# A change to a kernel

A Trainium2 kernel in Tile. Each change is traced through the code before it is run; then its result is given, and at the end why.

## The inputs

From the reference program:

~~~python
D_MODEL = 1024
BATCH = 1
SEQ = 256
DEPTH = 2
GRID_W = 64
CTX_LEN = 256
D_MIX = D_MODEL
HEAD_DIM = 64
ATT_W = D_MIX // 2
N_HEADS = ATT_W // HEAD_DIM
N_KV_HEADS = 2
GQA_GROUP = N_HEADS // N_KV_HEADS
KV_W = N_KV_HEADS * HEAD_DIM
CONV_W = D_MIX // 4
FOUR_W = D_MIX - ATT_W - CONV_W
FOUR_HEADS = 4
FOUR_HEAD_DIM = FOUR_W // FOUR_HEADS
CONV_K = 31
WINDOW = 128
BLOCK = 128
ROPE_BASE = 10000.0
EPS = 1e-6
NEG_INF = -1e30
SPLITS = (ATT_W, KV_W, KV_W, ATT_W, CONV_W, CONV_W, CONV_W, FOUR_W, FOUR_W)
IN_W = ATT_W + 2 * KV_W + ATT_W + 3 * CONV_W + 2 * FOUR_W
DEPTH_2 = 1
ROPE_THETA = 10000.0
RMS_EPS = 1e-6
Q_BLOCK = 128
A_HEADS = 8
A_KV_HEADS = 2
IDX_HEADS = 4
IDX_DIM = 64
TOPK_MAX = 256
B_PATTERNS = ((128, 1), (512, 4), (2048, 16))
B_N_GROUPS = 3
B_HEADS = 8
MEM_LEN = 256
M_HEADS = 4
M_HEAD_DIM = 128
BRANCH_WIDTH = 512
N_BRANCHES = 3
MOE_GROUPS = 4
EXPERTS_PER_GROUP = 4
N_EXPERTS = 16
MOE_TOPK = 2
EXPERT_HIDDEN = 512
IN_WIDTH = 6212
def setup_inputs(seed=0):
    out = dict(first_inputs(seed))
    for name, value in second_inputs(seed + 1).items():
        if name != "x":
            out[name + "_2"] = value
    return out
def setup_inputs(seed=0):
    import zlib
    import numpy as np
    out = dict(_drawn_inputs(seed))
    spreads = {}
    factors = {'attn_sink': 8.0,
     'conv_b': 3.333,
     'conv_ln_g': 4.75,
     'conv_ln_b': 3.989,
     'b_four': 4.503,
     'g_mem_2': 8.0,
     'b_gate_2': 2.725,
     'b_group_2': 29.84,
     'b_sub_2': 43.792,
     'g_final_2': 7.774,
     'g_ffn_2': 6.942}
    for name, (base, spread) in spreads.items():
        noise = np.random.default_rng([zlib.crc32(name.encode()), seed]).standard_normal(out[name].shape)
        drawn = base * np.exp(spread * noise) if base else spread * noise
        out[name] = jnp.asarray(drawn.astype(out[name].dtype))
    for name, factor in factors.items():
        out[name] = (out[name] * factor).astype(out[name].dtype)
    return out
~~~

## The kernel

This version passes the check below. Parts that the changes do not touch are left out, as marked.

~~~python
# ... lines 1 to 4 stand in the diff
import concourse.tile as tile
from concourse import mybir
F32 = mybir.dt.float32
F32R = mybir.dt.float32r
I32 = mybir.dt.int32
AF = mybir.ActivationFunctionType
OP = mybir.AluOpType
AX = mybir.AxisListType.X
PSUM = bass.MemoryType.PSUM
D = 1024
S = 256
KT = 8
CONV_K = 31
NEG = -1e30
EPS = 1e-6
CAP = 64
NE = 16
def _chunks(w, width, kt=None):
    k, c = w.shape
    return np.ascontiguousarray(
        w.reshape(k // 128, 128, c // width, width).transpose(2, 1, 0, 3)).reshape(c // width, 128, -1)
def _kchunks(w, kper, width):
    k, c = w.shape
    a = w.reshape(k // (128 * kper), kper, 128, c // width, width).transpose(3, 0, 2, 1, 4)
    return np.ascontiguousarray(a).reshape(c // width, k // (128 * kper), 128, -1)
def _fm(a):
    t, c = a.shape
    return np.ascontiguousarray(a.T.reshape(c // 128, 128, t).transpose(1, 0, 2))
def _col(v):
    return np.ascontiguousarray(v.reshape(-1, 128).T)
# ... lines 35 to 40 left out
def _half(cols):
    return cols.reshape(-1, 64)[:, _HALF].reshape(-1)
# ... lines 43 to 46 left out
def _shape_consts():
# ... lines 48 to 53 left out
    pos = np.where((p < 32)[:, None], (t // 64)[None, :], (t % 64)[None, :]).astype(np.float32)
    ang = (pos * fr[p % 16][:, None]).astype(np.float32).astype(f8)
    sg = np.where((p % 32) < 16, -1.0, 1.0)[:, None]
# ... lines 57 to 60 left out
    sg = np.where(d < 32, -1.0, 1.0)[:, None]
# ... lines 62 to 65 left out
    for qb in range(2):
        band.append(np.where(np.abs(q + 128 * qb - k) <= 128, 0.0, NEG))
        caus.append(np.where(k <= q + 128 * qb, 0.0, NEG))
        r = q + 128 * qb - k
        for w, dl in ((128, 1), (512, 4), (2048, 16)):
            m = np.where((r >= 0) & (r % dl == 0) & (r <= w), 0.0, NEG)
            dil.append(m[:, :128 * (qb + 1)])
    strict = (np.arange(128)[:, None] < np.arange(128)[None, :]).astype(np.float32)
    two = np.concatenate([np.eye(64), np.eye(64)], 0)
    comb = np.zeros((128, 2))
    comb[[0, 2], 0] = 1.0
# ... lines 77 to 88 stand in the diff
        for n, a in ps.items():
            lay[n] = (nm, off, a.shape[1])
            off += a.shape[1]
        c[nm] = (np.ascontiguousarray(np.concatenate([np.asarray(a, np.float32) for a in ps.values()], 1)), lay)
    a = np.arange(64)
    w = 2 * np.pi * np.outer(a, a) / 64
    z = np.zeros((64, 64))
    cd, sd = np.cos(w) / 8, np.sin(w) / 8
    cdb = np.concatenate([np.block([[cd, z], [z, cd]]), np.block([[-sd, z], [z, -sd]])], 1)
    a = np.arange(256)
    w = 2 * np.pi * (np.outer(a, a) % 256) / 256
    cn = np.concatenate([np.cos(w) / 16, np.sin(w) / 16], 1).reshape(2, 128, 512).transpose(1, 0, 2).reshape(128, 1024)
    full = np.concatenate([cdb, cn], 1).astype(np.float32)
    hi = _hi(full)
    lo = _hi((np.concatenate([cdb, cn], 1) - hi.astype(f8)).astype(np.float32))
    c["dft"] = np.ascontiguousarray(np.stack([hi, lo]))
    return c
def _lay(i):
    g = {k: np.asarray(v) for k, v in i.items()}
    a = {}
    a["xT"] = _fm(g["x"][0])
    a["cT"] = _fm(g["ctx"][0])
    a["mT"] = _fm(g["mem_2"][0])
    a["cc"] = np.ascontiguousarray(np.stack([_col(g["c"][0]), _col(g["c_ctx"])], 2)).reshape(128, 16)
    hp = _heads_pairs(8)
    order = np.concatenate([np.arange(1024, 2048), np.arange(0, 1024), np.arange(2048, 3072)])
    a["ada"] = np.stack([_kchunks(np.ascontiguousarray(w[:, order]), 2, 512) for w in g["w_ada"]])
    q, k, v, ga, ca, cb, gc, fu, gf = np.split(np.arange(2560), np.cumsum([512, 128, 128, 512, 256, 256, 256, 256])[:8])
    order = np.concatenate([k, v, q[hp], cb, ca, fu, ga[hp], gc, gf])
    a["win"] = np.stack([_chunks(np.ascontiguousarray(w[:, order]), 128) for w in g["w_in"]])
    rows = np.concatenate([hp, np.arange(512, 1024)])
# ... lines 120 to 122 left out
    aq, ak, av, iq, ik, iw, bq, bk, bv, mq = np.split(
        np.arange(6212), np.cumsum([512, 128, 128, 256, 64, 4, 1536, 1536, 1536, 512])[:9])
    ikp = _half(ik)
    o1 = [_half(iq), np.concatenate([ikp, ikp]), _half(ak), _half(aq)[_heads_pairs(8)], mq]
    for hb in range(2):
        for arr in (bq, bk):
            for gi in range(3):
                o1.append(_half(arr[gi * 512 + hb * 256:gi * 512 + hb * 256 + 256]))
    a["w2in"] = _chunks(np.ascontiguousarray(w2[:, np.concatenate(o1)]), 128)
    o1 = [bv[gi * 512 + hb * 256:gi * 512 + hb * 256 + 256] for hb in range(2) for gi in range(3)]
    a["w2bv"] = _kchunks(np.ascontiguousarray(w2[:, np.concatenate(o1)]), 4, 256)
    a["w2av"] = _kchunks(np.ascontiguousarray(w2[:, np.concatenate([av, iw])]), 4, 132)[0]
# ... lines 135 to 169 left out
def build(tc, I, out, C, KC):
    nc = tc.nc
    V, A, T, G = nc.vector, nc.scalar, nc.tensor, nc.gpsimd
# ... lines 173 to 175 left out
def _build(ctx, tc, nc, V, A, T, G, I, out, C, KC):
    const = ctx.enter_context(tc.tile_pool(name="const", bufs=1))
    wpool = ctx.enter_context(tc.tile_pool(name="weights", bufs=2))
    small = ctx.enter_context(tc.tile_pool(name="small", bufs=4))
    def act(o, i, f=AF.Copy, **kw):
        return A.activation(o, i, f, **kw)
    def tt(o, a, b, op):
        return V.tensor_tensor(o, a, b, op=op)
    def split(h, l, src):
        act(h, src)
        tt(l, src, h, OP.subtract)
    def mm(ps, l, r, first=True, last=True):
        T.matmul(ps, l, r, start=first, stop=last)
    def mm3(ps, a, b, first=True, last=True):
# ... lines 190 to 193 left out
    def wload(src, k, lo=None, hi=None, raw=None, pair=None):
        n = src.shape[-1]
        if raw is None:
            raw = wpool.tile([128, 1024], F32, name="wraw", bufs=4)
            nc.sync.dma_start(raw[:, :n], src)
        h, l = pair or (wpool.tile([128, 1024], F32R, name=t, bufs=3) for t in ("whi", "wlo"))
        nload[0] += 1
        if hi is None:
            act(h[:, :n], raw[:, :n])
        else:
            hi.tensor_copy(h[:, :n], raw[:, :n])
        (lo or (G if nload[0] % 3 == 0 else V)).tensor_tensor(l[:, :n], raw[:, :n], h[:, :n], op=OP.subtract)
        return tuple(x[:, :n].rearrange("p (k c) -> p k c", k=k) for x in (h, l))
# ... lines 207 to 209 left out
    G.dma_start(cols, I["cols"])
    tables = {}
    def table(pool, n, eng=G, after=None):
        tables[n] = pool.tile([128, I[n].shape[1]], F32, name=n)
        if after is not None:
            V.tensor_copy(tables[n][:, 0:1], after)
        eng.dma_start(tables[n], I[n])
    def K(n):
        t, o, w = KC[n]
        return tables[t][:, o:o + w]
    table(const, "kc0")
    def col(n, j=0):
        o, w = C[n]
        return cols[:, o + j:o + j + 1]
    def colw(n, j, w):
        o, _ = C[n]
        return cols[:, o + j:o + j + w]
    ident, ones = K("ident"), K("ones")
    fgm = const.tile([128, KT], F32, name="fgm")
    tt(fgm, colw("fg", 0, 8), colw("gmix", 0, 8), OP.mult)
    r12 = const.tile([128, 2, 2], F32, name="r12")
    rm = const.tile([128, 2, 2], F32, name="rm")
    def rsqrt_cols(ps, n, scale, eps, out=None):
        v = small.tile([128, 8], F32, name="rs_v")
        y = small.tile([128, 8], F32, name="rs_y")
        a = small.tile([128, 8], F32, name="rs_a")
        v, y, a = v[:, :n], y[:, :n], a[:, :n]
        V.tensor_scalar(v, ps, scale, eps, op0=OP.mult, op1=OP.add)
        V.tensor_scalar(y.bitcast(I32), v.bitcast(I32), -0.5, 1597463007.0, op0=OP.mult, op1=OP.add)
        V.tensor_scalar(v, v, -0.5, None, op0=OP.mult)
        for k in range(3):
            for i in range(n):
                c = slice(i, i + 1)
                V.scalar_tensor_tensor(a[:, c], y[:, c], v[:, c], y[:, c], op0=OP.mult, op1=OP.mult)
            o = out if out is not None and k == 2 else y
            V.scalar_tensor_tensor(o, a, 1.5, y, op0=OP.add, op1=OP.mult)
        return o
    def sumsq(ps, src, nk, nt, sqv, rhs=None):
        st = max(1, nk // 4)
        for k in range(0, nk, st):
            act(sqv[:, k:k + st], src[:, k:k + st], AF.Square)
        for t in range(nt):
            for k in range(nk):
                r = ones[:, 0:1] if rhs is None else rhs(k)
                mm(ps[:, t], sqv[:, k, t * 128:t * 128 + 128], r, k == 0, k == nk - 1)
# ... lines 255 to 267 stand in the diff
        r = rsqrt_cols(ps[:, :2], 2, 1.0 / D, EPS)
        pb = pp.tile([128, 512], F32, name="s", bufs=2)
        bcast(pb, r, 2)
        return pb[:, :256]
    def rope(o, ps, cos, sin, work, n):
        sh = work.tile([128, 2, 256], F32, name="rp_s", bufs=1)[:, :n]
        t1 = work.tile([128, 2, 256], F32, name="rp_t", bufs=1)[:, :n]
        mask = [(i + 16) % 32 for i in range(32)]
        cb = cos[:, None, :].to_broadcast([128, n, 256])
        sb = sin[:, None, :].to_broadcast([128, n, 256])
        V.stream_shuffle(sh, ps, mask)
        tt(t1, ps, cb, OP.mult)
        tt(sh, sh, sb, OP.mult)
        tt(o, t1, sh, OP.add)
    def scores_softmax(pp, ap, q, ks, mask, sink, scale, rscale=None):
        p = ap.tile([128, sum(k[0].shape[-1] for k in ks)], F32, name="p", bufs=pbufs[0])
        m = small.tile([128, 8], F32, name="sm")
        off, banks = 0, []
        for i, k in enumerate(ks):
            n = k[0].shape[-1]
            if not banks or banks[-1][1] + n > 512:
                banks.append([pp.tile([128, 512], F32, name="s", bufs=2), 0, off])
# ... lines 290 to 293 left out
        for i, (ps, n, o) in enumerate(banks):
            if mask is not None:
                V.tensor_tensor_reduce(out=p[:, o:o + n], in0=ps[:, :n], in1=mask[:, o:o + n], scale=1.0,
                                       scalar=-3.0e38, op0=OP.add, op1=OP.max, accum_out=m[:, i:i + 1])
            else:
                V.tensor_reduce(m[:, i:i + 1], ps[:, :n], axis=AX, op=OP.max)
        nm = m[:, 2:3]
        nscale = -scale if rscale is None else rscale[1]
# ... lines 302 to 308 left out
        src = p[:, :off] if mask is not None else banks[0][0][:, :off]
        act(p[:, :off], src, AF.Exp, bias=nm, scale=scale if rscale is None else rscale[0], accum_out=l)
# ... lines 311 to 318 left out
            ps = pp.tile([128, 512], F32, name="pt", bufs=2)
# ... lines 320 to 323 left out
    def first():
        with tc.high_priority(offset=1000000):
            yield
    A_ = slice(None)
    xpool = ctx.enter_context(tc.tile_pool(name="resid", bufs=1))
    xT = xpool.tile([128, KT, 256], F32, name="xT")
    right = ctx.enter_context(ExitStack())
    mpool = right.enter_context(tc.tile_pool(name="mem", bufs=1, side="right"))
    hp = ctx.enter_context(tc.tile_pool(name="acts", bufs=1))
    blk1 = ExitStack()
    w1p = blk1.enter_context(tc.tile_pool(name="blk1", bufs=1))
    work = blk1.enter_context(tc.tile_pool(name="work1", bufs=2))
    psum = ExitStack()
    pp = psum.enter_context(tc.tile_pool(name="ps", bufs=3, space=PSUM))
# ... lines 338 to 348 left out
    act(sct, ccv, AF.Tanh, scale=0.5)
    V.scalar_tensor_tensor(sct, sct, 1.0, ccv, op0=OP.add, op1=OP.mult)
    V.tensor_scalar(sct, sct, 0.5, None, op0=OP.mult)
    split(sc4[:, :, 0:2], sc4[:, :, 2:4], sct)
    ada = [w1p.tile([128, 24, 2], F32, name=f"ada{l}") for l in range(2)]
    def qraw(n):
        return work.tile([128, 512], F32, name=n, tag="qraw", bufs=3)
    def early(src, n):
        raw = pair = None
        if n % 8 >= 4:
            raw = work.tile([128, 1024], F32, name="wraw0", tag="pt_hi" if n % 2 else "pt_lo")
            nc.sync.dma_start(raw, src)
        i = n % 7
        if i in (3, 4):
            pair = [w1p.tile([128, 1024], F32R, name="whl0", tag=t) for t in (("uf_hi", "uf_lo"), ("u", "acc"))[i - 3]]
# ... lines 364 to 366 left out
        return wload(src, 2, V if n % 2 else G, None, raw, pair)
    def ada_block(l, b, load, late=False):
        ps = pp.tile([128, 512], F32, name="mm")
        for kh in range(4):
            w = load(I["ada"][l, b, kh], 4 * b + kh)
            for k in range(2):
# ... lines 373 to 382 stand in the diff
        bb = colw("bada", 24 * l + 4 * b, 4)
# ... lines 384 to 397 stand in the diff
        gt = w1p.tile([128, KT], F32, name="adagt", bufs=3)
        V.tensor_scalar(gt, ada[l][:, 16:24, j], 0.5, None, op0=OP.mult)
        return gt
    wkeep = w1p.tile([128, 4 * CONV_K], F32, name="wkeep")
    V.tensor_scalar(wkeep, colw("convw", 0, 4 * CONV_K), 0.5, None, op0=OP.mult)
    nsink = w1p.tile([128, 16], F32, name="nsink")
# ... lines 404 to 407 left out
    def scaled(l, j, src, raw):
        pb = rms(src, work, pp)
        g = w1p.tile([128, KT], F32, name="adag", bufs=2)
        for k in range(0, KT, 4):
            V.scalar_tensor_tensor(g[:, k:k + 4], ada[l][:, k:k + 4, j], 1.0, colw("ng", 8 * l + k, 4),
                                   op0=OP.add, op1=OP.mult)
        for k in range(KT):
            V.scalar_tensor_tensor(raw(k), src[:, k], g[:, k:k + 1], pb, op0=OP.mult, op1=OP.mult)
    def shifted(l, j, raw, dst, ks):
        for k in ks:
            s = ada[l][:, 8 + k, j:j + 1]
            hh, hl = dst(k)
            act(hh, raw(k), AF.Identity, bias=s)
            V.scalar_tensor_tensor(hl, raw(k), s, hh.bitcast(F32), op0=OP.add, op1=OP.subtract)
    def modulated(l, j, src, dst):
        pb = rms(src, work, pp)
        g = w1p.tile([128, KT], F32, name="adag", bufs=2)
        V.scalar_tensor_tensor(g, ada[l][:, 0:8, j], 1.0, colw("ng", 8 * l, 8), op0=OP.add, op1=OP.mult)
        for k in range(KT):
            r = work.tile([128, 256], F32, name="nraw")
            V.scalar_tensor_tensor(r, src[:, k], g[:, k:k + 1], pb, op0=OP.mult, op1=OP.mult)
            shifted(l, j, lambda k: r, dst, [k])
    def layer(l, hs):
        NX = 512 if l == 0 else 256
        ns = NX // 256
        def proj(ch, n):
            r = []
            for t in range(2):
                w = wload(I["win"][l, 2 * ch + t], KT)
                if t == 0 or n == 512:
                    ps = pp.tile([128, 512], F32, name="mm")
                po = ps if n == 512 else ps[:, t * 256:t * 256 + 256]
                o = 0
                for h, m in hs:
# ... lines 442 to 463 left out
            ps = pp.tile([128, 512], F32, name="pt", bufs=2)
# ... lines 465 to 512 left out
        acc = w1p.tile([128, 2, 2, 256], F32, name="acc")
# ... lines 514 to 532 left out
        def conv_norm():
            yc = u.rearrange("p a b c -> p (a b c)")[:, :2 * NX].rearrange("p (c t) -> p c t", c=2)
            cen = K("cen")
            af = acc.rearrange("p c s t -> p c (s t)")
# ... lines 537 to 545 left out
            pb = pp.tile([128, 512], F32, name="s", bufs=2)
# ... lines 547 to 560 left out
        def four():
            w4 = wload(I["wfour"][l], 2)
            for s in range(ns):
                ab = []
                for t in range(2):
                    ps = pp.tile([128, 512], F32, name="mm")
# ... lines 567 to 569 left out
                    ab.append(tuple(work.tile([128, 512], F32R, name=n) for n in ("ab_hi", "ab_lo")))
                    split(ab[t][0], ab[t][1], ps)
                ps = pp.tile([128, 512], F32, name="mm")
# ... lines 573 to 579 left out
                ft = tuple(work.tile([128, 512], F32R, name=n, tag="qraw", bufs=3) for n in ("f_hi", "f_lo"))
                split(ft[0], ft[1], ps)
                ps = pp.tile([128, 512], F32, name="mm")
                for m in range(2):
# ... lines 584 to 587 left out
                    V.scalar_tensor_tensor(yo, ps[:, m * 256:m * 256 + 256], col("bfour", 2 * l + m), yo,
                                           op0=OP.add, op1=OP.mult)
        def attention(seq):
            with first():
# ... lines 592 to 595 left out
        def split_y(seq, tag):
            ys = hpair(tag)
            for i in order:
                split(ys[0][:, i], ys[1][:, i], y[:, i, seq * 256:seq * 256 + 256])
            return ys
        def project(ys, j, gt, dst, each=None):
            for i in range(KT):
                w = wload(I["wout"][l, i], KT)
                ps = pp.tile([128, 512], F32, name="mm")[:, :256]
                for n, k in enumerate(order):
                    mm3(ps, sl(w, A_, k), sl(ys, A_, k), n == 0, n == KT - 1)
                if l == 0:
                    ada_step()
                V.scalar_tensor_tensor(dst[:, i], ps, gt[:, i:i + 1], dst[:, i], op0=OP.mult, op1=OP.add)
                if each is not None:
# ... lines 611 to 625 stand in the diff
        kvm.extend((kmT, vm))
        for t in range(4):
            w = wload(I["wmk"][t], KT)
            ps = pp.tile([128, 512], F32, name="mm")
            for k in range(KT):
                mm3(ps[:, :256], sl(w, A_, k), sl(mn, A_, k), k == 0, k == KT - 1)
            act(kmT[:, t], ps[:, :256])
        for ch in range(2):
            ps = pp.tile([128, 512], F32, name="mm")
            w = [wload(I["wmv"][ch, kh], 4) for kh in range(2)]
            for t in range(2):
                for k in range(KT):
                    mm3(ps[:, t * 256:t * 256 + 256], sl(mn, A_, k, slice(t * 128, t * 128 + 128)),
                        sl(w[k // 4], A_, k % 4), k == 0, k == KT - 1)
            act(vm[:, :, ch * 256:ch * 256 + 256], ps.rearrange("p (t c) -> p t c", t=2))
# ... lines 641 to 643 left out
    for t, n in ((xT, "xT"), (cT, "cT")):
        nc.sync.dma_start(t, I[n])
    blocks = [ada_block(0, b, early, True) for b in range(4)]
    def ada_first(b):
        for i in range(4):
            next(blocks[b])
            if i == 1 and b:
                next(blocks[b - 1])
# ... lines 652 to 654 left out
    scaled(0, 0, xT, lambda k: raw[:, k, half[0]])
    scaled(0, 1, cT, lambda k: raw[:, k, half[1]])
    ada_first(3)
    for b in range(2):
        if b:
            next(blocks[3])
        for k in range(4 * b, 4 * b + 4):
            for j, c in enumerate(half):
# ... lines 663 to 666 left out
    G.dma_start(dft, I["dft"].rearrange("h p c -> p h c"))
# ... lines 668 to 684 left out
    L.project(ysx, 0, gx, xT)
    hx = hpair("hA")
    modulated(1, 0, xT, lambda k: (hx[0][:, k], hx[1][:, k]))
    L.project(ysc, 1, gc, cT)
    hc = hpair("hB")
    L = layer(1, [(hx, 256), (hc, 256)])
    modulated(1, 1, cT, lambda k: (hc[0][:, k], hc[1][:, k]))
# ... lines 692 to 708 stand in the diff
    a1 = work.tile([128, 256], F32, name="sqa", bufs=1)
    a2 = work.tile([128, 256], F32, name="nraw")
    def normed(k):
        f = fgm[:, k:k + 1]
        act(nn[0][:, k], xT[:, k], scale=f)
        V.scalar_tensor_tensor(nn[1][:, k], xT[:, k], f, nn[0][:, k].bitcast(F32), op0=OP.mult, op1=OP.subtract)
        for a, kw in ((a1, {}), (a2, {"scale": col("fg", k)})):
            sq = work.tile([128, 256], F32, name="sq", bufs=2)
            act(a if k == 0 else sq, xT[:, k], AF.Square, **kw)
            if k:
                G.tensor_tensor(a, a, sq, op=OP.add)
    def wtile(src, x, ps, nk=KT, xi=None):
        w = wload(src, nk)
        for k in range(nk):
            mm3(ps, sl(w, A_, k), sl(x, A_, k) if xi is None else xi(k), k == 0, k == nk - 1)
    def pair(src, t0, x=nn):
        ps = pp.tile([128, 512], F32, name="mm")
        for t in range(2):
            wtile(src[t0 + t], x, ps[:, t * 256:t * 256 + 256])
        return ps.rearrange("p (n t) -> p n t", n=2)
    def natural(src, x, width):
        ps = pp.tile([128, 512], F32, name="mm")
        w = [wload(src[kh], 4) for kh in range(2)]
# ... lines 732 to 736 left out
    L.project(ysx, 0, gx, xT, normed)
    piq = pair(I["w2in"], 0)
    pik = pair(I["w2in"], 2)
    ps = pp.tile([128, 512], F32, name="s", bufs=2)
    for i, a in enumerate((a1, a2)):
        for t in range(2):
            mm(ps[:, 2 * i + t:2 * i + t + 1], a[:, t * 128:t * 128 + 128], ones)
    r = rsqrt_cols(ps[:, 0:2], 2, 1.0 / D, EPS, r12[:, 0])
    r2 = small.tile([128, 8], F32, name="r2")
    tt(r2[:, 0:2], r, r, OP.mult)
    tt(r2[:, 0:2], r2[:, 0:2], ps[:, 2:4], OP.mult)
    r2 = rsqrt_cols(r2[:, 0:2], 2, 1.0 / D, EPS)
    tt(r12[:, 1], r12[:, 0], r2, OP.mult)
    rr = r12[:, 1]
    for i, f in enumerate((1.0, -1.0)):
        V.tensor_scalar(rm[:, i], rr, f * 128 ** -0.5, None, op0=OP.mult)
    blk1.close()
    npool = ctx.enter_context(tc.tile_pool(name="normed", bufs=1, reuse_waits="tile"))
    blk2 = ExitStack()
    w2p = blk2.enter_context(tc.tile_pool(name="blk2", bufs=1, reuse_waits="tile"))
    work = blk2.enter_context(tc.tile_pool(name="work2", bufs=2, reuse_waits="tile"))
    e2 = ExitStack()
    e2p = e2.enter_context(tc.tile_pool(name="early2", bufs=1, side="right", reuse_waits="tile"))
    table(e2p, "kc2")
    def residual():
        pb = pp.tile([128, 512], F32, name="mm")
# ... lines 763 to 782 left out
    pb = pp.tile([128, 512], F32, name="s", bufs=2)
# ... lines 784 to 797 left out
    ps = natural(I["w2av"], nn, 132)
# ... lines 799 to 804 left out
    def index_mask(qb):
# ... lines 806 to 824 left out
        src = sc
        for rnd in range(8):
            V.max(m8, src)
            V.match_replace(wk, m8, src, -3.0e38)
            src = wk
        mk = e2p.tile([128, 256], F32, name="dmask", bufs=2)[:, :n]
        tt(mk, wk, sc, OP.is_equal)
        V.scalar_tensor_tensor(mk, mk, NEG, caus, op0=OP.mult, op1=OP.add)
# ... lines 833 to 847 left out
    for c2 in range(2):
        mq = split_pair(pair(I["w2in"], 8 + 2 * c2), "aq", 2)
        with first():
            for jj in range(2):
                h = 2 * c2 + jj
                kh = tuple(e2p.tile([128, 256], F32R, name=n, bufs=1) for n in ("km_hi", "km_lo"))
# ... lines 854 to 888 left out
            ps = pp.tile([128, 512], F32, name="mm")
# ... lines 890 to 924 left out
    R1, H1, PF = 17, 2, 2
    mraw = right.enter_context(tc.tile_pool(name="moeraw", bufs=1, side="right", reuse_waits="tile"))
    mx = mpool.tile([128, 2, 1024], F32, name="mx", tag="cT")
    def expert_chunks():
        for e in range(NE + 1):
            if e < NE:
                for n in ("w1", "w3"):
                    for ch in range(4):
                        yield I[n][e, ch]
            if e:
                for c in range(2):
                    for kk in range(2):
                        yield I["w2"][e - 1, c, kk]
    chunks = expert_chunks()
    fetched = []
    def fetch(after=None):
        n = fetch.n % (R1 + 8)
        if after is not None and fetch.n >= R1 + 2:
            return
        fetch.n += 1
        if n < R1:
            raw = mraw.tile([128, 1024], F32, name="wraw", bufs=R1)
        elif n < R1 + 2:
            raw = mx[:, n - R1]
        elif n < R1 + 4:
            raw = xT.rearrange("p (i k) t -> p i (k t)", i=2)[:, n - R1 - 2]
        else:
            raw = wpool.tile([128, 1024], F32, name="wraw", bufs=4)
        if after is not None:
            G.tensor_copy(raw[:, 0:1], after)
        nc.sync.dma_start(raw, next(chunks))
        fetched.append(raw)
    fetch.n = 0
    mg = []
    for m in range(KT):
        gt = gts.pop(0)
        mr = work.tile([128, 2, 256], F32, name="raw")[:, 0]
        for b in range(3):
            ps = pp.tile([128, 512], F32, name="s", bufs=2)
            wtile(I["wbr"][m, b], None, ps[:, :256], 4, lambda k: sl(ys[2 * b + k // 2], A_, k % 2))
            if b == 0:
                V.scalar_tensor_tensor(mr, gt[:, b], 1.0, ps[:, :256], op0=OP.add, op1=OP.mult)
            else:
                V.scalar_tensor_tensor(gt[:, b], gt[:, b], 1.0, ps[:, :256], op0=OP.add, op1=OP.mult)
                tt(mr, mr, gt[:, b], OP.add)
        if m % 2 == 0:
            mg.append((bvt[:, 2 + m // 2 & 3, 0], bvt[:, 2 + m // 2 & 3, 1]))
        split(mg[-1][0][:, m % 2], mg[-1][1][:, m % 2], mr)
        if m + NG < KT:
            gates(m + NG)
        for _ in range(PF):
            fetch(mr[:, 0:1])
    xn = hp.tile([128, 2, 2, 1024], F32R, name="xn", tag="hB")
# ... lines 978 to 988 stand in the diff
        for b in range(2):
            T.transpose(ps[:, b * 128:b * 128 + 128], xs[:, b * 128:b * 128 + 128], ident)
        split(xn[0][:, :, k * 128:k * 128 + 128], xn[1][:, :, k * 128:k * 128 + 128],
              ps[:, :256].rearrange("p (b c) -> p b c", b=2))
        for b in range(2):
            mm(pl[b][:, :20], xT[:, k, b * 128:b * 128 + 128], wr[:, k], k == 0, k == KT - 1)
    for i in range(KT):
        ps = pp.tile([128, 512], F32, name="mm")
        wtile(I["wout2"][i], None, ps[:, :256], KT, lambda k: sl(mg[k // 2], A_, k % 2))
        V.scalar_tensor_tensor(xT[:, i], ps[:, :256], 0.5, xT[:, i], op0=OP.mult, op1=OP.add)
# ... lines 999 to 1009 stand in the diff
                               op0=OP.mult, op1=OP.add)
    blk2.close()
    psum.close()
    moe = ctx.enter_context(tc.tile_pool(name="moe", bufs=1, reuse_waits="tile"))
    mw = ctx.enter_context(tc.tile_pool(name="moework", bufs=2, reuse_waits="tile"))
    pp = ctx.enter_context(tc.tile_pool(name="ps3", bufs=1, reuse_waits="tile", space=PSUM))
# ... lines 1016 to 1047 stand in the diff
        exf, mf, sf = (x.rearrange("p b g e -> p (b g) e") if x is ex else x.rearrange("p b g -> p (b g)")
                       for x in (ex, mx, sm))
        V.tensor_reduce(mf, lf, axis=AX, op=OP.max)
        tt(exf, lf, mf[:, :, None].to_broadcast([128, 10, 4]), OP.subtract)
        act(exf, exf, AF.Exp)
        V.tensor_reduce(sf, exf, axis=AX, op=OP.add)
        V.reciprocal(sf, sf)
        cw = t("cw", 2, 16)
        c4 = cw.rearrange("p b (g e) -> p b g e", g=4)
        tt(c4, ex[:, :, 1:5], sm[:, :, 1:5, None].to_broadcast([128, 2, 4, 4]), OP.mult)
        tt(cw, cw, m16, OP.mult)
        tot = t("tot", 2)
        V.tensor_reduce(tot, cw, axis=AX, op=OP.add)
        V.reciprocal(tot, tot)
        tt(tot, tot, sm[:, :, 0], OP.mult)
        for b in range(2):
            V.tensor_copy(cr[:, b, :, 0], rffn[:, b:b + 1].to_broadcast([128, NE]))
            V.tensor_scalar(cw[:, b], cw[:, b], tot[:, b:b + 1], None, op0=OP.mult)
# ... lines 1066 to 1077 stand in the diff
            for b in range(2):
                for k in range(4):
                    mm(acc[b][c][:, k * 128:k * 128 + 128], xT[:, 4 * c + k, b * 128:b * 128 + 128], ident, k == 0, False)
    LO = {0, 2, 5, 7, 10}
# ... lines 1082 to 1087 stand in the diff
        raw = fetched[mload.n]
        mload.n += 1
        n = mload.n - 1
        lo, hi = G if mload.n % 12 in LO else V, V if mload.n % 12 in HI else None
        if n < 5:
            lo, hi = G, None
        if n >= 12 * NE - 4:
            lo, hi = V, None
        pair = None
        if mload.n % (3 + H1) >= 3:
            pair = [moe.tile([128, 1024], F32R, name=t, bufs=H1) for t in ("whi", "wlo")]
        return wload(raw, 2, lo, hi, raw, pair)
    mload.n = 0
    def gather(e):
        P = mw.tile([128, 2, 4, CAP], F32R, name="P")
        for b in range(2):
            tt(P[:, b], K("iota")[:, None, :].to_broadcast([128, 4, CAP]),
               slot[:, b, e:e + 4, None].to_broadcast([128, 4, CAP]), OP.is_equal)
        xg = hp.tile([128, KT, 4, 128], F32R, name="xg", tag="hA")
        for k in range(KT):
            g = GT[k % len(GT)]
            ps = pp.tile([128, 512], F32, name=g, bufs={"T": 1, "H": 2, "Y": 1}[g])
            for i in range(2):
                for b in range(2):
                    mm(ps[:, i * 256:i * 256 + 256], xn[i][:, b, k * 128:k * 128 + 128],
                       P[:, b], b == 0, b == 1)
            o, i = xg[:, k].rearrange("p e (i s) -> p i e s", i=2), ps.rearrange("p (i e s) -> p i e s", i=2, e=4)
            if GE[k % len(GE)] == "A":
                act(o, i)
            else:
                V.tensor_copy(o, i)
        return xg, P
    def hidden(e, xg, P):
        pe = mw.tile([128, 2, 2, CAP], F32, name="pe")
        for b in range(2):
            G.tensor_copy(pe[:, b], P.bitcast(F32)[:, b, e % 4:e % 4 + 1].to_broadcast([128, 2, CAP]))
        ps = pp.tile([128, 512], F32, name="T")
# ... lines 1125 to 1128 left out
        sel = mw.tile([128, 256], F32R, name="sel")
        act(sel, ps[:, :256])
        wrow = small.tile([128, 8], F32, name="wrow")
        V.tensor_copy(wrow[:, :2], ps[:, 256:258])
        H = []
        for i in range(2):
            ps = pp.tile([128, 512], F32, name="H", bufs=2)
            for ch in range(4):
                w = mload()
                for k in range(2):
                    for j in range(2):
                        mm(ps, xg[:, 2 * ch + k, e % 4], w[j][:, k], ch == 0 and k == 0 and j == 0,
                           ch == 3 and k == 1 and j == 1)
            hs = mw.tile([128, 512], F32, name="hs", bufs=2)
            act(hs, ps, scale=wrow[:, i:i + 1])
            H.append(hs)
        ps = pp.tile([128, 512], F32, name="T")
        pv4 = ps.rearrange("p (i t s) -> p i t s", i=2, t=4)
        for i in range(2):
# ... lines 1148 to 1191 stand in the diff
        for b in range(2):
            raw = mw.tile([128, 1024], F32, name="xnraw", tag="yhl", bufs=2)
            tt(raw, xn[0][:, b].bitcast(F32), xn[1][:, b].bitcast(F32), OP.add)
            V.tensor_scalar(raw, raw, rffn[:, b:b + 1], None, op0=OP.mult)
            for c in range(2):
                ps = pp.tile([128, 512], F32, name="H", bufs=2)
# ... lines 1198 to 1200 left out
        with tc.For_i(0, NE) as e:
            hid = mw.tile([128, 4, 256], F32, name="fhid", tag="yhl", bufs=2)
            for i, src in enumerate(("w1", "w3")):
                pss = [pp.tile([128, 512], F32, name="fh", tag=n, bufs=k) for n, k in (("T", 1), ("Y", 1), ("H", 2), ("H", 2))]
                for ch in range(4):
                    raw = wpool.tile([128, 1024], F32, name="wraw", bufs=4)
                    nc.sync.dma_start(raw, I[src][bass.ds(e, 1), ch].rearrange("o p c -> (o p) c"))
# ... lines 1208 to 1212 left out
                for t in range(4):
                    v, h2 = pss[t][:, :256], hid[:, t]
                    if i == 0:
                        act(h2, v, AF.Tanh, scale=0.5)
                        V.scalar_tensor_tensor(h2, h2, 1.0, v, op0=OP.add, op1=OP.mult)
                    else:
                        V.scalar_tensor_tensor(h2, h2, 0.5, v, op0=OP.mult, op1=OP.mult)
            for c in range(2):
                pss = [pp.tile([128, 512], F32, name="fy", tag=n) for n in ("T", "Y")]
                for kk in range(2):
                    raw = wpool.tile([128, 1024], F32, name="wraw", bufs=4)
                    nc.sync.dma_start(raw, I["w2"][bass.ds(e, 1), c, kk].rearrange("o p c -> (o p) c"))
                    for b in range(2):
                        for k in range(2):
                            mm(pss[b], hid[:, 2 * kk + k, b * 128:b * 128 + 128], raw[:, k * 512:k * 512 + 512],
                               kk == 0 and k == 0, kk == 1 and k == 1)
                for b in range(2):
                    t = mw.tile([128, 512], F32, name="hs", bufs=2)
                    V.tensor_scalar(t, pss[b], over[:, b, 0:1], None, op0=OP.mult)
                    tt(acc[b][c], acc[b][c], t, OP.add)
# ... lines 1233 to 1251 stand in the diff
    arrays, lay = _lay(inputs)
    arrays = {"in_" + n: a for n, a in arrays.items()}
    kc = {}
    for n, a in _shape_consts().items():
        if n == "dft":
            arrays["in_dft"] = a
# ... lines 1258 to 1263 left out
    out = nc.dram_tensor("out", (S, D), F32, kind="ExternalOutput").ap()
# ... lines 1265 to 1267 left out
    return r.results[0]["out"].reshape(1, S, D)
~~~

## The check

Each version is built for the chip and then run in the instruction-level simulator with its race detector on. The run must end, and the outputs must be finite and agree with the reference within bounds. A version can fail by a data race, a semaphore race, a deadlock, NaN or inf, wrong values, a read of memory that it has not written, or a refusal by the build. The simulator fills memory that was never written with NaN and refuses most reads of bytes that still belong to an earlier tile. Tile gives a tile its slot at its first write; tiles of one tag take their slots in the order in which the code first writes them, while other ready work may be reordered; a deadlock over slots is found when the kernel is built.

## Change 1, to the kernel above

~~~diff
--- before.py
+++ after.py
@@ -1,4 +1,4 @@
-from contextlib import ExitStack, contextmanager
+from contextlib import ExitStack, contextmanager, nullcontext
 from types import SimpleNamespace
 import numpy as np
 import concourse.bass as bass
@@ -77,12 +77,12 @@
     comb[[1, 3], 1] = 1.0
     cen = np.stack([np.eye(128) - 1.0 / 256, np.full((128, 128), -1.0 / 256)], 1).reshape(128, 256)
     i = np.arange(4)
-    prior = np.concatenate([(i[None, :] < i[:, None]).reshape(1, 16), (i[None, :] > i[:, None]).reshape(1, 16)], 1)
+    least = np.where(i[None, :] < i[:, None], 0.0, 2.0 ** -126) + np.where(i[None, :] == i[:, None], 1.0, 0.0)
     parts = {"kc0": {"ident": ident, "ones": np.ones((128, 1)), "comb": comb},
              "kc1": {"cos1": rope1[0], "sin1": rope1[1], "cen": cen, "band": np.concatenate([band[0], np.zeros((128, 256)), band[1]], 1)},
              "kc2": {"cos2": rope2[0], "sin2": rope2[1], "caus0": caus[0][:, :128], "caus1": caus[1],
                      "dil0": np.concatenate(dil[:3], 1), "dil1": np.concatenate(dil[3:], 1)},
-             "kc3": {"strict": strict, "two": two, "prior": np.broadcast_to(prior, (128, 32)),
+             "kc3": {"strict": strict, "two": two, "least": np.broadcast_to(least.reshape(1, 16), (128, 16)),
                      "iota": np.broadcast_to(np.arange(1.0, 65.0), (128, 64))}}
     for nm, ps in parts.items():
         off, lay = 0, {}
@@ -255,13 +255,13 @@
     def bcast(ps, r, nt):
         for t in range(nt):
             mm(ps[:, t * 128:t * 128 + 128], r[:, t:t + 1].to_broadcast([128, 128]), ident)
-    def rms(src, work, pp):
+    def rms(src, work, pp, E=V):
         acc = work.tile([128, 256], F32, name="sqa", bufs=1)
         act(acc, src[:, 0], AF.Square)
         for k in range(1, KT):
             sq = work.tile([128, 256], F32, name="sq", bufs=2)
             act(sq, src[:, k], AF.Square)
-            tt(acc, acc, sq, OP.add)
+            E.tensor_tensor(acc, acc, sq, op=OP.add)
         ps = pp.tile([128, 512], F32, name="s", bufs=2)
         for t in range(2):
             mm(ps[:, t:t + 1], acc[:, t * 128:t * 128 + 128], ones)
@@ -373,10 +373,12 @@
                 for i in range(2):
                     mm(ps[:4], sc4[:, 2 * kh + k], w[i][:, k], kh == 0 and k == 0 and i == 0,
                        kh == 3 and k == 1 and i == 1)
-            if kh < 3 or late:
+            if kh < 3 or late == 1:
                 yield
         row = qraw("row")
         act(row[:4], ps[:4])
+        if late == 2:
+            yield
         pc = pp.tile([128, 512], F32, name="mm")
         for t in range(4):
             mm(pc[:, 2 * t:2 * t + 2], row[:4, t * 128:t * 128 + 128], K("comb")[:4])
@@ -384,14 +386,26 @@
         tt(ada[l][:, 4 * b:4 * b + 4], pc[:, :8].rearrange("p (t j) -> p t j", j=2),
            bb[:, :, None].to_broadcast([128, 4, 2]), OP.add)
         yield
+    LT = 1
+    LI = 0
     def ada_rest():
+        prev = None
         for l, b in ((0, 4), (0, 5), (1, 0), (1, 1), (1, 2), (1, 3), (1, 4), (1, 5)):
-            yield from ada_block(l, b, lambda src, n: wload(src, 2, G))
+            g = ada_block(l, b, lambda src, n: wload(src, 2, G), LT)
+            for i in range(4):
+                next(g)
+                if i == LI and prev:
+                    next(prev)
+                yield
+            prev = g
+        if LT:
+            next(prev)
+        yield
     rest = ada_rest()
     nrest = [0]
     def ada_step(n=1):
         for _ in range(n):
-            if nrest[0] < 32:
+            if nrest[0] < 33:
                 next(rest)
                 nrest[0] += 1
     def ada_gate(l, j):
@@ -611,15 +625,20 @@
                     each(i)
         return SimpleNamespace(**{f.__name__: f for f in (
             keys_values, queries, glu, gates, attention, four_in, conv, four, conv_norm, split_y, project)})
-    def memory_kv():
+    def memory_norm():
         mT = mpool.tile([128, KT, 256], F32, name="mT", tag="cT")
         nc.sync.dma_start(mT, I["mT"])
         mn = hpair("hB")
-        pb = rms(mT, work, pp)
+        E = {"V": V, "G": G}
+        ME = "GVG"
+        pb = rms(mT, work, pp, E[ME[0]])
         for k in range(KT):
             r = work.tile([128, 256], F32, name="nraw")
-            V.scalar_tensor_tensor(r, mT[:, k], col("gmem", k), pb, op0=OP.mult, op1=OP.mult)
-            split(mn[0][:, k], mn[1][:, k], r)
+            E[ME[1]].scalar_tensor_tensor(r, mT[:, k], col("gmem", k), pb, op0=OP.mult, op1=OP.mult)
+            act(mn[0][:, k], r)
+            E[ME[2]].tensor_tensor(mn[1][:, k], r, mn[0][:, k], op=OP.subtract)
+        return mn
+    def memory_kv(mn):
         t = mpool.tile([128, 2048], F32, name="kvm", tag="cT")
         kmT = t[:, :1024].rearrange("p (h t) -> p h t", h=4)
         vm = t[:, 1024:].rearrange("p (t c) -> p t c", t=2)
@@ -692,17 +711,26 @@
     L.queries()
     L.glu()
     L.keys_values()
+    MP = 0
+    if MP == 0:
+        mn = memory_norm()
     L.gates(6)
     L.gates(7)
+    if MP == 1:
+        mn = memory_norm()
     L.attention(0)
+    if MP == 2:
+        mn = memory_norm()
     L.conv()
     L.gates(8)
     L.gates(9)
     L.four_in()
+    if MP == 3:
+        mn = memory_norm()
     L.four()
-    memory_kv()
+    memory_kv(mn)
     L.conv_norm()
-    ada_step(32)
+    ada_step(33)
     gx = ada_gate(1, 0)
     ysx = L.split_y(0, "hA")
     nn = hpair("hB")
@@ -978,11 +1006,21 @@
     xn = xn[:, 0], xn[:, 1]
     acc = w2p.tile([128, 256], F32, name="msq", tag="gate", bufs=2)
     pl = [pp.tile([128, 512], F32, name="s", bufs=2) for _ in range(2)]
+    rffn = npool.tile([128, 2], F32, name="rffn")
     def tokens(k):
         sq = w2p.tile([128, 256], F32, name="msq1", tag="gate", bufs=2)
-        act(acc if k == 0 else sq, xT[:, k], AF.Square)
-        if k:
-            tt(acc, acc, sq, OP.add)
+        if k == KT - 1:
+            with first():
+                tt(sq, xT[:, k], xT[:, k], OP.mult)
+                ps = pp.tile([128, 512], F32, name="pt", bufs=2)
+                for b in range(2):
+                    for j, a in enumerate((acc, sq)):
+                        mm(ps[:, b:b + 1], a[:, b * 128:b * 128 + 128], ones, j == 0, j == 1)
+                rsqrt_cols(ps[:, :2], 2, 1.0 / D, EPS, rffn)
+        else:
+            act(acc if k == 0 else sq, xT[:, k], AF.Square)
+            if k:
+                tt(acc, acc, sq, OP.add)
         xs = work.tile([128, 2, 256], F32, name="raw")[:, 0]
         V.tensor_scalar(xs, xT[:, k], col("gffn", k), None, op0=OP.mult)
         ps = pp.tile([128, 512], F32, name="pt", bufs=2)
@@ -999,11 +1037,6 @@
         if i:
             tokens(i - 1)
     tokens(KT - 1)
-    ps = pp.tile([128, 512], F32, name="pt", bufs=2)
-    for b in range(2):
-        mm(ps[:, b:b + 1], acc[:, b * 128:b * 128 + 128], ones)
-    rffn = npool.tile([128, 2], F32, name="rffn")
-    rsqrt_cols(ps[:, :2], 2, 1.0 / D, EPS, rffn)
     lg = npool.tile([128, 2, 20], F32, name="lg")
     for b in range(2):
         V.scalar_tensor_tensor(lg[:, b], pl[b][:, :20], rffn[:, b:b + 1], colw("br", 0, 20),
@@ -1016,32 +1049,27 @@
     def t(n, *shape):
         return moe.tile([128, *shape], F32, name=n)
     lf = lg.rearrange("p b (g e) -> p (b g) e", e=4)
-    full = [128, 10, 4, 4]
-    lj, li = lf[:, :, None, :].to_broadcast(full), lf[:, :, :, None].to_broadcast(full)
-    bf, af = t("before", 10, 4, 4), t("after", 10, 4, 4)
-    prior = K("prior").rearrange("p (o i j) -> p o i j", o=2, j=4)
-    tt(bf, lj, li, OP.is_ge)
-    tt(af, lj, li, OP.is_gt)
-    tt(bf, bf, prior[:, 0:1].to_broadcast(full), OP.mult)
-    tt(af, af, prior[:, 1:2].to_broadcast(full), OP.mult)
-    tt(bf, bf, af, OP.add)
     rank = t("rank", 2, 5, 4)
-    V.tensor_reduce(rank.rearrange("p b g e -> p (b g) e"), bf, axis=AX, op=OP.add)
     oh = t("oh", 2, 4)
-    V.tensor_scalar(oh, rank[:, :, 0], 1.0, None, op0=OP.is_lt)
     mt = t("mt", 2, 4, 4)
-    V.scalar_tensor_tensor(mt, rank[:, :, 1:5], 2.0, oh[:, :, :, None].to_broadcast([128, 2, 4, 4]),
-                           op0=OP.is_lt, op1=OP.mult)
     m16 = mt.rearrange("p b g e -> p b (g e)")
-    onesq = ones[:, 0:1].to_broadcast([128, 128])
+    slot = moe.tile([128, 2, 16], F32, name="slot")
+    acc = [pp.tile([128, 512], F32, name=f"acc{i}") for i in range(3)]
     pr = pp.tile([128, 512], F32, name="T")
-    mm(pr[:, 0:16], K("strict"), m16[:, 0])
-    mm(pr[:, 16:32], K("strict"), m16[:, 1], True, False)
-    mm(pr[:, 16:32], onesq, m16[:, 0], False, True)
-    mm(pr[:, 32:48], onesq, m16[:, 0], True, False)
-    mm(pr[:, 32:48], onesq, m16[:, 1], False, True)
-    slot = moe.tile([128, 2, 16], F32, name="slot")
-    V.scalar_tensor_tensor(slot, pr[:, 0:32].rearrange("p (b e) -> p b e", b=2), 1.0, m16, op0=OP.add, op1=OP.mult)
+    with first():
+        full = [128, 10, 4, 4]
+        bf = t("before", 10, 4, 4)
+        tt(bf, lf[:, :, None, :].to_broadcast(full), lf[:, :, :, None].to_broadcast(full), OP.subtract)
+        tt(bf, bf, K("least").rearrange("p (o i j) -> p o i j", o=1, j=4).to_broadcast(full), OP.is_ge)
+        V.tensor_reduce(rank.rearrange("p b g e -> p (b g) e"), bf, axis=AX, op=OP.add)
+        V.tensor_scalar(oh, rank[:, :, 0], 1.0, None, op0=OP.is_lt)
+        V.scalar_tensor_tensor(mt, rank[:, :, 1:5], 2.0, oh[:, :, :, None].to_broadcast([128, 2, 4, 4]),
+                               op0=OP.is_lt, op1=OP.mult)
+        onesq = ones[:, 0:1].to_broadcast([128, 128])
+        mm(pr[:, 0:16], K("strict"), m16[:, 0])
+        mm(pr[:, 16:32], K("strict"), m16[:, 1], True, False)
+        mm(pr[:, 16:32], onesq, m16[:, 0], False, True)
+        V.scalar_tensor_tensor(slot, pr[:, 0:32].rearrange("p (b e) -> p b e", b=2), 1.0, m16, op0=OP.add, op1=OP.mult)
     def weights():
         mx, sm = t("mx", 2, 5), t("sm", 2, 5)
         ex = t("ex", 2, 5, 4)
@@ -1066,12 +1094,15 @@
             V.tensor_scalar(cr[:, b, :, 1], cw[:, b], rffn[:, b:b + 1], None, op0=OP.mult)
         V.tensor_scalar(over, slot, float(CAP), None, op0=OP.is_gt)
         tt(over, over, cw, OP.mult)
+        for b in range(2):
+            mm(pr[:, 32:48], onesq, m16[:, b], b == 0, b == 1)
         cnt = t("cnt", 1)
         V.tensor_reduce(cnt, pr[:, 32:48], axis=AX, op=OP.max)
         V.tensor_copy(cnti, cnt)
     cr, over = t("cr", 2, NE, 2), t("over", 2, NE)
     cnti = moe.tile([128, 1], I32, name="cnti")
-    acc = [[pp.tile([128, 512], F32, name=f"acc{b}{c}") for c in range(2)] for b in range(2)]
+    acc.append(pp.tile([128, 512], F32, name="acc3"))
+    acc = acc[0::2], acc[1::2]
     two = K("two")
     def residual():
         for c in range(2):
@@ -1082,6 +1113,7 @@
     HI = {1, 3, 6, 8, 11}
     GE = "AV"
     GT = "THH"
+    GO = "1" == "1"
     def mload():
         while len(fetched) <= mload.n:
             fetch()
@@ -1148,44 +1180,62 @@
             for t in range(4):
                 mm(pv4[:, i, t], H[i][:, t * 128:t * 128 + 128], two)
         th = mw.tile([128, 4, CAP], F32, name="th")
+        hl = mw.tile([128, 4, 2, CAP], F32R, name="hl")
         act(th, pv4[:, 0], AF.Tanh, scale=0.5)
-        V.scalar_tensor_tensor(th, th, 1.0, pv4[:, 0], op0=OP.add, op1=OP.mult)
-        V.scalar_tensor_tensor(th, th, 0.5, pv4[:, 1], op0=OP.mult, op1=OP.mult)
-        hl = mw.tile([128, 4, 2, CAP], F32R, name="hl")
-        split(hl[:, :, 0], hl[:, :, 1], th)
+        E = G if e == NE - 1 else V
+        E.scalar_tensor_tensor(th, th, 1.0, pv4[:, 0], op0=OP.add, op1=OP.mult)
+        E.scalar_tensor_tensor(th, th, 0.5, pv4[:, 1], op0=OP.mult, op1=OP.mult)
+        act(hl[:, :, 0], th)
+        E.tensor_tensor(hl[:, :, 1], th, hl[:, :, 0], op=OP.subtract)
         return sel, hl
     def output(e, sel, hl):
+        last = e == NE - 1
         yc = []
         for c in range(2):
             yhl = mw.tile([128, 2, 512], F32R, name="yhl", bufs=2)
             yc.append(yhl)
-            ps = pp.tile([128, 512], F32, name="Y")
+            n = "H" if last else "Y"
+            ps = pp.tile([128, 512], F32, name=n, bufs=1 + (n == "H"))
             for kk in range(2):
                 w = mload()
-                for k in range(2):
-                    for j in range(2):
-                        mm(ps, hl[:, 2 * kk + k].rearrange("p a s -> p (a s)"), w[j][:, k],
-                           kk == 0 and k == 0 and j == 0, kk == 1 and k == 1 and j == 1)
-            split(yhl[:, 0], yhl[:, 1], ps)
+                with first() if last and c == 0 else nullcontext():
+                    for k in range(2):
+                        for j in range(2):
+                            mm(ps, hl[:, 2 * kk + k].rearrange("p a s -> p (a s)"), w[j][:, k],
+                               kk == 0 and k == 0 and j == 0, kk == 1 and k == 1 and j == 1)
+            with first() if last and c == 0 else nullcontext():
+                split(yhl[:, 0], yhl[:, 1], ps)
         for c in range(2):
             for b in range(2):
                 for j in range(2):
-                    mm(acc[b][c], sel[:, b * 128:b * 128 + 128], yc[c][:, j],
-                       False, e == NE - 1 and j == 1)
+                    mm(acc[b][c], sel[:, b * 128:b * 128 + 128], yc[c][:, j], False, last and j == 1)
     residual()
     prev, xg = None, gather(0)
     weights()
     for e in range(NE):
         cur = hidden(e, *xg)
-        if e % 4 == 3 and e < NE - 1:
+        if GO and e % 4 == 3 and e < NE - 1:
             xg = gather(e + 1)
         if e:
             output(e - 1, *prev)
+        if not GO and e % 4 == 3 and e < NE - 1:
+            xg = gather(e + 1)
         prev = cur
     last = hp.tile([128, 3072], F32, name="last", tag="hA")
     gfin = last[:, :1024]
     G.dma_start(gfin, I["rows"][1:2].to_broadcast([128, 1024]))
     output(NE - 1, *prev)
+    ms = small.tile([128, 8], F32, name="ms")
+    o = [mraw.tile([128, 1024], F32, name="wraw", bufs=R1) for _ in range(2)]
+    def normal():
+        for c in range(2):
+            for b in range(2):
+                sq = mw.tile([128, 512], F32, name="sq", tag="hs", bufs=2)
+                act(sq, acc[b][c], AF.Square, accum_out=ms[:, 4 + 2 * c + b:5 + 2 * c + b])
+                if c == 0:
+                    tt(o[b][:, :512], acc[b][0], gfin[:, :512], OP.mult)
+        tt(ms[:, 0:2], ms[:, 4:6], ms[:, 6:8], OP.add)
+    normal()
     most = nc.values_load(cnti[0:1, 0:1], min_val=0, max_val=S)
     with tc.If(most > CAP):
         xf = last[:, 1024:].rearrange("p (k t) -> p k t", k=KT)
@@ -1233,19 +1283,14 @@
             nxt = mw.tile([128, 2, 16], F32, name="nxt")
             V.tensor_copy(nxt[:, :, 0:15], over[:, :, 1:16])
             V.tensor_copy(over[:, :, 0:15], nxt[:, :, 0:15])
-    ms = small.tile([128, 8], F32, name="ms")
-    for b in range(2):
-        for c in range(2):
-            sq = mw.tile([128, 512], F32, name="sq", tag="yhl", bufs=2)
-            act(sq, acc[b][c], AF.Square, accum_out=ms[:, 4 + 2 * c + b:5 + 2 * c + b])
-    tt(ms[:, 0:2], ms[:, 4:6], ms[:, 6:8], OP.add)
+        normal()
     r = rsqrt_cols(ms[:, 0:2], 2, 1.0 / D, EPS)
     for b in range(2):
-        o = mw.tile([128, 1024], F32, name="o", tag="yhl", bufs=2)
+        f = r[:, b:b + 1]
+        act(o[b][:, :512], o[b][:, :512], scale=f)
+        V.scalar_tensor_tensor(o[b][:, 512:], acc[b][1], f, gfin[:, 512:], op0=OP.mult, op1=OP.mult)
         for c in range(2):
-            V.scalar_tensor_tensor(o[:, c * 512:c * 512 + 512], acc[b][c], r[:, b:b + 1], gfin[:, c * 512:c * 512 + 512],
-                                   op0=OP.mult, op1=OP.mult)
-        nc.sync.dma_start(out[b * 128:b * 128 + 128], o)
+            (A if c else nc.sync).dma_start(out[b * 128:b * 128 + 128, c * 512:c * 512 + 512], o[b][:, c * 512:c * 512 + 512])
 def kernel(**inputs):
     import concourse.bacc as bacc
     from concourse.bass_utils import run_bass_kernel_spmd
~~~

### Trace

1. Hunks in order.
   - `nullcontext` is imported.
   - `prior` (32 columns of kc3) becomes `least` (16 columns).
   - `rms` gets an engine argument `E`.
   - `ada_block` tests `late == 1` and `late == 2`.
   - `ada_rest` delays each block's tail, and the limit goes from 32 to 33.
   - `memory_kv` is split into `memory_norm` and `memory_kv(mn)`, partly on GpSimd (SBUF tag "hB", PSUM tag "s").
   - `tokens(7)` forms the last square on V and produces `rffn` (PSUM tag "pt").
   - The rank computation is rewritten with `least`, and the count matmuls into `pr[:, 32:48]` move into `weights`.
   - `acc` is allocated as three tiles plus one.
   - `hidden` selects `E = G if e == NE - 1 else V` for the gated product over `th` and `pv4`.
   - `output` uses tag "H" for the last expert.
   - `normal()` with `o` from the `mraw` slots replaces the tail norm, and the output goes out as four half-row DMAs.

2. Does the new rank agree with the old one? For j<i, `least` is 0.0, so `lj - li >= 0` counts a tie, as before. For j>i it is 2^-126, so only a positive difference counts. For j==i it is 2^-126 + 1.0, rounded to 1.0 in F32, and 0 >= 1 is false. `rearrange("p (o i j) -> p o i j", o=1, j=4)` gives [128,1,4,4], which broadcasts to [128,10,4,4]. The layout entry has width 16, and no printed read of `K("prior")` is left. The rank is equivalent, apart from subnormal differences.

3. Generator counts. With `LT = 1`, each block yields four times for kh 0..3 and once after its tail. In `ada_rest`, trip 0 takes four `next(g)` and yields four times. Trip 1 takes `next(g)`, then at i == LI == 0 `next(prev)`, which runs block 0's tail to its final yield. Trip 7 finishes block 6 in the same way. Then `next(prev)` runs block 7's tail, followed by one yield. The total is 8*4 + 1 = 33, and `nrest[0] < 33` agrees. `prev` is advanced exactly once after its four, so no StopIteration arises. The starting blocks pass `True`, which equals 1, and keep their five yields. Block (0,5) is now complete at step 9 rather than 8. The `ada_step` calls before `ada_gate(0, ...)` stand in left-out lines, so that point stays undecided.

4. `memory_norm` with `ME = "GVG"`. In `rms`, `E.tensor_tensor(acc, acc, sq, op=OP.add)` on G touches `acc` and `sq`, both from `work`, which is SBUF. The product `E[ME[1]].scalar_tensor_tensor(r, mT[:, k], col("gmem", k), pb, ...)` reads `pb`, a PSUM view, and `ME[1]` is "V", so it is legal. The subtraction on G reads `r` and `mn[0]` and writes `mn[1]`, all SBUF. The selection string thus keeps the PSUM operand off GpSimd here.

5. `mn = hpair("hB")` is now written before `gates(6)` and read in `memory_kv(mn)`. `mT` (tag "cT") is last read in `memory_norm`, before `kvm` takes the same tag. `L` was built from `hc` in "hB". Do later calls such as `four_in` still read `hc`? The body of `four_in` is left out, so this placement cannot be closed from the printed lines.

6. `tokens(7)`: `acc` holds squares 0..6, and `sq` is the eighth. Per column b the two matmuls have start flags True, False and accumulate `acc` then `sq`. Column 1's start clears has_written bits of column 0 only after column 0's group has ended. `rsqrt_cols(..., rffn)` writes the declared [128,2] tile, and `lg` reads it afterwards. The values are intact.

7. The `pr` tile. `weights()` is called after `gather(0)`, and gather's k=0 tile has tag "T" with one buffer. Can the moved matmuls `mm(pr[:, 32:48], onesq, m16[:, b], b == 0, b == 1)` still run? They need only `m16` and the slot read of `pr`, neither of which depends on gather's "T" tile. The scheduler may place this ready work ahead of the waiting first write. The removed code had a `cnt` read of `pr` in the same position. No cycle is seen. The new start flag clears bits of columns 0..31, whose groups are already complete.

8. The banks of ps3 are T 1, H 2, Y 1 and acc 4, which is 8 of 8. `acc[0::2], acc[1::2]` gives (0,2),(1,3), indexable as `acc[b][c]`. `bufs=1 + (n == "H")` gives 2 for H.

9. `hidden` for e = 0..14 takes `E = V`: `E.scalar_tensor_tensor(th, th, 1.0, pv4[:, 0], ...)` runs on V with one PSUM tensor input, which is legal. The loop `for e in range(NE)` also reaches e = 15 = NE - 1, where `E = G`. What memory is `pv4` then? `ps = pp.tile([128, 512], F32, name="T")` and `pv4 = ps.rearrange(...)`, with `pp` rebound to `tile_pool(name="ps3", ..., space=PSUM)`. Both `G.scalar_tensor_tensor` instructions, with `pv4[:, 0]` and `pv4[:, 1]`, therefore give GpSimd a PSUM operand. The Trainium skill's PSUM page states that GpSimd cannot touch PSUM and that any GpSimd op with a PSUM operand fails the back end's verifier. No copy to SBUF stands between: `th` is copied out by the tanh activation, but `pv4` itself is read. `G` is named explicitly, so no engine choice can reroute it.

10. The tail. `o` takes two of the 17 `wraw` slots after `output(NE - 1)` has made all 192 loads. `normal()` writes `ms[:, 4:8]` and both `o[b][:, :512]` halves before `r`, and again inside the If. The upper halves are written before their DMAs. Nothing fails here on the printed lines.

11. Weighing. The steps 3 and 5 points rest on unseen lines. The certain fault is step 9: instructions emitted unconditionally at trace time that read PSUM on an engine without a PSUM port. It would be met while the kernel is built, before any simulation. The forecast is a refusal by the build.

Verdict before the run: the build refuses it (chance of passing: 3 in 100).

### Result

The version was refused by the build.

~~~text
ValueError: I-13103: Engine Pool is invalid for TensorScalarPtr instruction. Must be DVE. A scalar_tensor_tensor runs only on the Vector engine (DVE), and the compiler refuses the program. Use nc.vector.scalar_tensor_tensor
  line 1311, in kernel: build(tc, ins, out, lay, kc)
  line 175, in build: _build(ctx, tc, nc, V, A, T, G, I, out, C, KC)
  line 1216, in _build: cur = hidden(e, *xg)
  line 1186, in hidden: E.scalar_tensor_tensor(th, th, 1.0, pv4[:, 0], op0=OP.add, op1=OP.mult)
~~~

## Trying a fix

Step 9 found the instruction. At `e == NE - 1`, `E` is `G`; the message rejects Pool for `scalar_tensor_tensor` itself, before its PSUM operand `pv4` matters. Both products need `V`. The SBUF-only subtraction may keep `E`, and `memory_norm` already uses `V` through `ME[1]`.

~~~diff
--- before.py
+++ after.py
@@ -1184,6 +1184,6 @@
         act(th, pv4[:, 0], AF.Tanh, scale=0.5)
         E = G if e == NE - 1 else V
-        E.scalar_tensor_tensor(th, th, 1.0, pv4[:, 0], op0=OP.add, op1=OP.mult)
-        E.scalar_tensor_tensor(th, th, 0.5, pv4[:, 1], op0=OP.mult, op1=OP.mult)
+        V.scalar_tensor_tensor(th, th, 1.0, pv4[:, 0], op0=OP.add, op1=OP.mult)
+        V.scalar_tensor_tensor(th, th, 0.5, pv4[:, 1], op0=OP.mult, op1=OP.mult)
         act(hl[:, :, 0], th)
         E.tensor_tensor(hl[:, :, 1], th, hl[:, :, 0], op=OP.subtract)
~~~

Both products now run on `V` for every expert, with one PSUM input each, as they did before the change. The last `hl` subtraction stays on `G` and touches only SBUF, like the subtraction in `wload`. No tile or slot is added. The remaining risk is a fault that the refusal hid: the `pr` order around `gather(0)`, the earlier use of "hB" by `memory_norm`, or the delayed `ada` blocks. Passing is more likely than not. Chance of passing: 82 in 100.

The patched version passed the check.

The run confirms that the two products on `V` cure the refusal, and that the rest of the change builds and passes with them; the patched version was not run on a chip. It gives up the move of the last expert's two products to GpSimd, and keeps the `hl` subtraction there. No order is added, and the printed lines show no other place to mend. No run tested the change's other hunks one by one.

## Why change 1 failed

The rule that decides the case is the one that the message states: `scalar_tensor_tensor` is an instruction of the Vector engine alone. The pair of opcode and engine is refused, whatever memory the operands lie in.

The PSUM breach of step 9 is a second rule on the same two lines, and copying `pv4` to SBUF would have cured that one only. Before the change both products were written on `V`, which meets both rules.

On a chip. The build refuses this version, so no program exists and nothing reaches a chip.

The trace in hindsight. Step 9 decided it on the right instructions but by another rule: it blamed the PSUM operand, while the message objects to the opcode on Pool. The patched version has neither fault. Step 7 is false where it says "The removed code had a `cnt` read of `pr`": the line `V.tensor_reduce(cnt, pr[:, 32:48], axis=AX, op=OP.max)` is unchanged context, and only the matmuls moved. The recounts hold: 8 * 4 + 1 = 33 steps, 8 banks, 16 * 12 = 192 loads. Steps 3 and 5 rested on left-out lines. The patched version keeps those lines and passes, which settles both doubts for this check, along with the slot order in step 7.

To carry over. When an instruction is moved to GpSimd through an engine variable, check for every value of the variable that the engine accepts that opcode, then that no operand lies in PSUM; `scalar_tensor_tensor` is Vector only.
